# A change to a kernel

A Trainium2 kernel in raw Bass. Each change is traced through the code before it is run; then its result is given, and at the end why.

## The inputs

From the reference program:

~~~python
D_MODEL = 1024
BATCH = 1
SEQ = 1024
DEPTH = 2
DEC_BATCH = 8
DEC_SEQ = 8
PAST_LEN = 8192
PAGE_SIZE = 128
N_EVEN = (DEPTH + 1) // 2
N_ODD = DEPTH // 2
HEAD_DIM = 64
SB_HEADS = 8
SB_WIDTH = SB_HEADS * HEAD_DIM
SB_BLOCK = 128
SSM_WIDTH = D_MODEL // 2
SSM_GROUP = 16
SSM_GROUPS = SSM_WIDTH // SSM_GROUP
SSM_STATE = 64
DIL_PATTERNS = ((128, 1), (512, 4), (2048, 16))
DIL_HEADS = 4
DIL_WIDTH = DIL_HEADS * HEAD_DIM
DIL_BLOCK = 128
ML_HEADS = 4
ML_HEAD_DIM = 128
ML_WIDTH = ML_HEADS * ML_HEAD_DIM
ML_CHUNK = 64
D_FF = 4 * D_MODEL
ROPE_THETA = 10000.0
LN_EPS = 1e-5
DN_ALPHA = (2 * DEPTH) ** 0.25
DN_BETA = (8 * DEPTH) ** -0.25
EVEN_IN = 3 * SB_WIDTH + SSM_WIDTH
EVEN_OUT = SB_WIDTH + SSM_WIDTH
ODD_IN = 3 * len(DIL_PATTERNS) * DIL_WIDTH + 4 * ML_WIDTH + 2 * ML_HEADS
ODD_OUT = DIL_WIDTH + ML_WIDTH
kernel_name = "hybrid_sb_s5_dilated_mlstm_step"
~~~

The reference program's inputs, by name, type and shape:

~~~text
x_prompt: float32 [1, 1024, 1024]
x_sample: float32 [8, 8, 1024]
cache_sb_kv: float32 [1, 640, 128, 2, 8, 64]
state_ssm: float32 [1, 8, 2, 32, 64]
cache_dil0_kv: float32 [1, 8, 128, 2, 4, 64]
cache_dil1_kv: float32 [1, 8, 512, 2, 4, 64]
cache_dil2_kv: float32 [1, 8, 2048, 2, 4, 64]
state_mlstm_c: float32 [1, 8, 4, 128, 128]
state_mlstm_n: float32 [1, 8, 4, 128]
state_mlstm_m: float32 [1, 8, 4]
page_table: int32 [8, 64]
w_in_even: float32 [1, 1024, 2048]
w_out_even: float32 [1, 1024, 1024]
sb_bias: float32 [1, 8]
ssm_lambda_re: float32 [1, 32, 64]
ssm_lambda_im: float32 [1, 32, 64]
ssm_log_dt: float32 [1, 32]
ssm_b_re: float32 [1, 32, 64, 16]
ssm_b_im: float32 [1, 32, 64, 16]
ssm_c_re: float32 [1, 32, 16, 64]
ssm_c_im: float32 [1, 32, 16, 64]
ssm_d: float32 [1, 32, 16]
ssm_w_glu: float32 [1, 512, 512]
w_in_odd: float32 [1, 1024, 4360]
w_out_odd: float32 [1, 768, 1024]
mlstm_b_if: float32 [1, 2, 4]
ln_mix_g: float32 [2, 1024]
ln_mix_b: float32 [2, 1024]
ln_ffn_g: float32 [2, 1024]
ln_ffn_b: float32 [2, 1024]
ffn_w1: float32 [2, 1024, 4096]
ffn_w2: float32 [2, 4096, 1024]
~~~

## The kernel

This version passes the check below. Parts that the changes do not touch are left out, as marked.

~~~python
from contextlib import ExitStack
import numpy as np
import concourse.bass as bass
import concourse.mybir as mybir
F32 = mybir.dt.float32
I32 = mybir.dt.int32
F32R = mybir.dt.float32r
ALU = mybir.AluOpType
ACT = mybir.ActivationFunctionType
AX = mybir.AxisListType
P = 128
SEQ = 1024
DB, DS = 8, 8
NSMP = DB * DS
NT = SEQ + NSMP
D = 1024
KD = D // P
TT = 9
# ... lines 19 to 22 left out
SBH, HD = 8, 64
PAGE, NPAGES = 128, 64
# ... lines 25 to 46 left out
def load_exp_and_ln(nc):
    nc.scalar.add_instruction(mybir.InstLoadActFuncSet(name=nc.get_next_instruction_name(), act_func_set_id=EXP_AND_LN,
                                                       engine=mybir.EngineType.Activation, ins=[], outs=[]))
class Chain:
    def __init__(self, eng, sem, base=0):
        self.eng, self.sem, self.n, self.base = eng, sem, 0, base
    def __call__(self, ins):
        self.n += 1
        ins.then_inc(self.sem, 1)
# ... lines 56 to 71 left out
def norm_and_turn(K, tag, gain=None, bias=None, outs=None, parts=None):
# ... lines 73 to 75 left out
    with ExitStack() as ctx:
        sb = lambda name, shape: ctx.enter_context(nc.sbuf_tensor(f"{tag}_{name}", shape, F32))
# ... lines 78 to 84 left out
        with nc.Block() as block:
# ... lines 86 to 96 left out
            def _(v):
# ... lines 98 to 105 left out
                def normalise(t):
# ... lines 107 to 109 left out
                    v.tensor_scalar(K.x[0:r, t, :], K.x[0:r, t, :], agg[0:r, t, 0:1], rstd[0:r, t:t + 1],
                                    ALU.subtract, ALU.mult).then_inc(centred, 1)
# ... lines 112 to 115 left out
                def copy_out(t):
                    r = rows_of(t)
                    if low is not None:
                        for h in range(2):
                            v.wait_ge(high, 2 * t + h + 1)
                            f, cols = slice(4 * h, 4 * h + 4), slice(t * P, t * P + r)
                            v.tensor_tensor(low[:, f, cols], banks[(2 * t + h) % 4][:, :, 0:r], high_part[:, f, cols].bitcast(F32), ALU.subtract).then_inc(copied[h], 1)
# ... lines 123 to 176 left out
def project_even(K, T):
    nc, io = K.nc, K.io
    w_in = io["w_in_even"][0].rearrange("(k p) n -> p k n", p=P)
    with ExitStack() as ctx:
# ... lines 181 to 195 left out
        last = {s: max(i for i, u in enumerate(units) if u[0] == s) + 1 for s in range(4)}
# ... lines 197 to 211 left out
        with nc.Block() as block:
            @block.sync
            def _(sp):
                for s, (col, _) in enumerate(SLABS[:2]):
                    sp.dma_start(slab[s][:, :, :], w_in[:, :, col:col + 512]).then_inc(w_loaded[s], 16)
                for s in (2, 3):
                    sp.wait_ge(done, last[s - 2])
                    sp.dma_start(slab[s - 2][:, :, :], w_in[:, :, SLABS[s][0]:SLABS[s][0] + 512]).then_inc(w_loaded[s - 2], 16)
                for t in range(TT):
# ... lines 221 to 223 left out
                    for kind, src in (("kn", kn[0:r, t % 2, :]), ("v", T["v"][0:r, t, :])):
                        which, n = nth[(1, kind, t, 0, 512)]
                        sp.wait_ge(copied[which], n)
                        sp.dma_start(rows[:, 0 if kind == "kn" else 1, :], src).then_inc(
# ... lines 228 to 261 left out
def stick_prompt(K, T):
# ... lines 263 to 265 left out
    with ExitStack() as ctx:
        sb = lambda name, shape: ctx.enter_context(nc.sbuf_tensor("sp_" + name, shape, F32))
# ... lines 268 to 277 left out
        with nc.Block() as block:
# ... lines 279 to 360 left out
            def _(g):
                step = Chain(g, pool)
                g.wait_ge(loaded, 48)
                for u in range(NU):
                    ke = (units[u][1] + 1) * P
                    g.wait_ge(summed, u + 1)
                    step(g.tensor_tensor(z[:, u % 3, 0:ke], z[:, u % 3, 0:ke], l[:, u % 3, 0:ke], ALU.subtract))
# ... lines 368 to 394 left out
ROWS = SBH * DS
def stick_sample(K, T):
# ... lines 397 to 400 left out
    with ExitStack() as ctx:
        sb = lambda name, shape, dt=F32: ctx.enter_context(nc.sbuf_tensor("ss_" + name, shape, dt))
# ... lines 403 to 407 left out
        table = sb("table", [1, DB * NPAGES], I32)
        bias, cap, ones, carry, carry0 = sb("bias", [P, 1]), sb("cap", [P, 1]), sb("ones", [P, 1]), sb("carry", [P, 1]), sb("carry0", [P, 4])
        mask, zn, ln_, wnT = sb("mask", [P, 2, 4, NSMP]), sb("zn", [P, 4, NSMP]), sb("ln", [P, 4, NSMP]), sb("wnT", [NSMP, 4, P])
        newacc, hmask, sel, om = sb("newacc", [P, 4, HW]), sb("hmask", [P, HW]), sb("sel", [P, 2 * DS]), sb("om", [P, HW])
# ... lines 412 to 415 left out
        S = {n: K.sem("ss_" + n) for n in (
            "tab", "ld", "set", "qbd", "zn", "dve", "wn", "wnt", "wntc", "pvn", "newacc", "qcur", "k_turned", "logits",
            "z_ready", "capped", "exp1", "log1p", "summed", "arg", "weights", "w_turned", "wT_ready", "pv_done", "om",
            "sel", "out", "cap", "znc", "ne1", "nln", "nsum")}
        kv_loaded = [[K.sem(f"ss_kv{i}_{b}") for b in range(2)] for i in range(4)]
        k_copied = [K.sem("ss_kca"), K.sem("ss_kcv")]
        with nc.Block() as block:
            @block.sync
            def _(sp):
                sp.dma_start(table[:, :], io["page_table"].rearrange("b n -> (b n)").rearrange("(a n) -> a n", a=1)).then_inc(S["tab"], 16)
                for half in range(2):
                    for h in range(SBH):
                        p = half * ROWS + h * DS
                        sp.dma_start(bias[p:p + DS, :], io["sb_bias"][0, h:h + 1].partition_broadcast(DS)).then_inc(S["ld"], 16)
# ... lines 430 to 434 left out
                with sp.Fori(0, DB // 2) as i:
                    for s in range(STEPS):
                        sp.wait_ge(S["pv_done"], i * STEPS + s + 1)
                        for j in range(4):
                            at = (j // 2) * NPAGES + NPAGES - 2 - 2 * s + j % 2
                            page = sp.value_load(table[0:1, bass.ds(i * (2 * NPAGES) + at, 1)], min_val=0, max_val=n_pool - 1)
                            sp.dma_start(kv[s % 4][:, j, :], cache[bass.ds(page, 1), :, :]).then_inc(kv_loaded[s % 4][j // 2], 16)
            @block.tensor
            def _(pe):
# ... lines 444 to 463 left out
                with pe.Fori(0, DB // 2) as i:
# ... lines 465 to 514 left out
                    for c in range(4):
                        mm = pe.matmul(wb[:, 256 + c * 2 * DS:256 + (c + 1) * 2 * DS], om[:, c * P:(c + 1) * P], sel[:, :],
# ... lines 517 to 519 left out
            def _(v):
# ... lines 521 to 524 left out
                for j in range(4):
                    for hh in range(2):
                        lo, at = HD * hh, (2 * j + hh) * DS
                        v.tensor_copy(qbd[lo:lo + HD, :, j, at:at + DS],
# ... lines 529 to 543 left out
                step(v.tensor_tensor(flat(zn[:, :, :]), flat(zn[:, :, :]), flat(ln_[:, :, :]), ALU.subtract))
# ... lines 545 to 555 left out
                with v.Fori(0, DB // 2) as i:
# ... lines 557 to 590 left out
                    v.tensor_copy(K.xT[:, 0:4, bass.ds(SEQ + i * (2 * DS), 2 * DS)],
                                  wb[:, 256:256 + 8 * DS].rearrange("p (a b) -> p a b", a=4)).then_inc(S["out"], 1)
            @block.gpsimd
            def _(g):
                g.sem_inc(S["arg"], 2)
                with g.Fori(0, DB // 2) as i:
                    for s in range(STEPS):
                        g.wait_ge(S["summed"], i * STEPS + s + 1)
                        g.tensor_tensor(z[:, s % 2, :], z[:, s % 2, :], l[:, s % 2, :], ALU.subtract).then_inc(S["arg"], 1)
# ... lines 600 to 639 left out
SJ = SG * SS // P
TC = 128
# ... lines 642 to 648 left out
def state_space(K, T):
    nc, io = K.nc, K.io
    uT = T["uT"]
    with ExitStack() as ctx:
        sb = lambda name, shape, dt=F32: ctx.enter_context(nc.sbuf_tensor("s5_" + name, shape, dt))
# ... lines 654 to 657 left out
        cT = bpad
        cn = sb("cn", [P, 2, 4, 2, SS])
        E = sb("E", [P, 2, SJ, TC])
        tmp = sb("tmp", [P, 2, SJ * TC // 2])
# ... lines 662 to 665 left out
        with nc.Block() as block:
            @block.sync
            def _(sp):
                flat = lambda n: io[n][0].rearrange("g p -> (g p)").rearrange("(j p) -> p j", p=P)
                with nc.allow_non_contiguous_dma(reason="small"):
                    sp.dma_start(lam[:, 0, :], flat("ssm_lambda_re"), allow_slow_non_contiguous=True).then_inc(ld, 16)
                    sp.dma_start(lam[:, 1, :], flat("ssm_lambda_im"), allow_slow_non_contiguous=True).then_inc(ld, 16)
                    for half in range(2):
                        src = io["ssm_log_dt"][0].rearrange("(j a) -> a j", a=2)[half]
                        sp.dma_start(ldt[half * SS:(half + 1) * SS, :], src.partition_broadcast(SS), allow_slow_non_contiguous=True).then_inc(ld, 16)
# ... lines 676 to 684 left out
            (dt, lrdt, th, n_, red, mag, sn, cs_, ar, ai, den, rden, am1, t0, t1, gr, gi, ab) = (cf[:, k, :] for k in range(18))
# ... lines 686 to 695 left out
            def _(v):
# ... lines 697 to 727 left out
                tt(gr, t0, rden, ALU.mult)
                tt(t0, ai, lr, ALU.mult)
                tt(t1, am1, li, ALU.mult)
                tt(t0, t0, t1, ALU.subtract)
                tt(gi, t0, rden, ALU.mult)
                wide = lambda c: c.unsqueeze(2).to_broadcast([P, SJ, SC])
                tt(bb[:, 0], bn[:, 0], wide(gr), ALU.mult)
                tt(tmpb[:, :, :], bn[:, 1], wide(gi), ALU.mult)
                tt(bb[:, 0], bb[:, 0], tmpb[:, :, :], ALU.subtract)
                tt(bb[:, 1], bn[:, 1], wide(gr), ALU.mult)
                tt(tmpb[:, :, :], bn[:, 0], wide(gi), ALU.mult)
                tt(bb[:, 1], bb[:, 1], tmpb[:, :, :], ALU.add)
                step(v.memset(K.x[:, 0:4, :].rearrange("p a b -> p (a b)"), 0.0))
                for r in range(2):
                    for half in range(2):
                        lo = half * SS
                        for jj in range(4):
                            at = 32 * jj + SC * half
                            v.tensor_copy(bpad[lo:lo + SS, r, jj::4, at:at + SC], bb[lo:lo + SS, r, jj::4, :]).then_inc(own, 1)
                            step.n += 1
                v.wait_ge(own, step.n)
                v.sem_inc(pt, 100)
                step(v.tensor_copy(E[:, 0, :, 0:1], cs_.unsqueeze(2)))
                step(v.tensor_copy(E[:, 1, :, 0:1], sn.unsqueeze(2)))
                m = 1
                while m < TC:
                    er, ei = E[:, 0, :, 0:m], E[:, 1, :, 0:m]
                    lr_, li_ = (E[:, r, :, m - 1:m].to_broadcast([P, SJ, m]) for r in range(2))
                    ta, tb = (tmp[:, q, 0:SJ * m].rearrange("p (j m) -> p j m", j=SJ) for q in range(2))
                    tt(ta, er, lr_, ALU.mult)
                    tt(tb, ei, li_, ALU.mult)
                    tt(E[:, 0, :, m:2 * m], ta, tb, ALU.subtract)
                    tt(ta, er, li_, ALU.mult)
                    tt(tb, ei, lr_, ALU.mult)
                    tt(E[:, 1, :, m:2 * m], ta, tb, ALU.add)
                    m *= 2
                for r in range(2):
                    for j in range(SJ // 4):
                        n = r * 4 + j
                        v.wait_ge(pc, n + 1)
                        step(v.tensor_copy(bT[:, r, 4 * j:4 * j + 4, :], stt[n][:, :, :]))
                step(v.memset(K.x[:, 0:4, :].rearrange("p a b -> p (a b)"), 0.0))
                v.sem_inc(pt, 1)
                for r in range(2):
                    v.wait_ge(pc, 9 + r)
                    for half in range(2):
                        lo = half * SS
                        for jj in range(4):
                            at = 32 * jj + SC * half
                            step(v.tensor_scalar(cT[lo:lo + SS, r, jj::4, at:at + SC], stt[r][lo:lo + SS, :, at:at + SC],
                                                 1.0 if r == 0 else -1.0, None, ALU.mult))
                v.wait_ge(pc, 11)
                for r in range(2):
                    step(v.tensor_copy(h0[:, r], stt[2][:, :, :].rearrange("p a b -> p (a b)")[:, 0:2 * SJ * DB]
                                       .rearrange("p (j b r) -> p r j b", b=DB, r=2)[:, r]))
            @block.tensor
            def _(pe):
                pe.wait_ge(pt, 100)
                for r in range(2):
                    for j in range(SJ // 4):
                        for c in range(4):
                            mm = pe.transpose(stt[r * 4 + j][:, c, :], bpad[:, r, 4 * j + c, :], K.ident[:, :])
                        mm.then_inc(pc, 1)
                pe.wait_ge(pt, 101)
                for r in range(2):
                    for q in range(4):
                        mm = pe.transpose(stt[r][:, q, :], cn[:, r, q].rearrange("p a b -> p (a b)"), K.ident[:, :])
                    mm.then_inc(pc, 1)
                for j in range(SJ):
                    mm = pe.transpose(stt[2][:, :, :].rearrange("p a b -> p (a b)")[:, j * 2 * DB:(j + 1) * 2 * DB], h0n[:, j, :],
                                      K.ident[0:2 * DB, 0:2 * DB])
                mm.then_inc(pc, 1)
        T.update(mag=cf[:, 5, :], bT=bT, cT=cT, E=E, ssm_d=ssm_d, h0=h0)
        state_space_scan(K, T, stt, ctx)
def state_space_scan(K, T, bank, ctx):
    nc, io = K.nc, K.io
    uT, mag, bT, cT, E = T["uT"], T["mag"], T["bT"], T["cT"], T["E"]
    JG = 4
    NCH, NJG = SEQ // TC, SJ // JG
    units = [(c, g) for c in range(NCH) for g in range(NJG)]
    NU = len(units)
# ... lines 809 to 822 stand in the diff
    xin = [[flat(bank[2 * s + r]) for r in range(2)] for s in range(2)]
    y_bank = [flat(bank[4]), flat(bank[5])]
    SU = NJG
    all_units = units + [(NCH, g) for g in range(NJG)]
    NA = len(all_units)
    def span(c):
        return (c * TC, TC) if c < NCH else (SEQ, NSMP)
    def table(r, g, c):
        e = E[:, r, g * JG:(g + 1) * JG, :]
        return e if c < NCH else e[:, :, 0:DS].unsqueeze(2).to_broadcast([P, JG, DB, DS])
    def view(ap2d, c):
        n = span(c)[1]
        a = ap2d[:, 0:JG * n].rearrange("p (j t) -> p j t", j=JG)
        return a if c < NCH else a.rearrange("p j (b t) -> p j b t", b=DB)
    with nc.Block() as block:
        @block.tensor
        def _(pe):
            def inputs(u):
                c, g = all_units[u]
                t0, n = span(c)
                if u >= 2:
                    pe.wait_ge(rot, u - 1)
                for r in range(2):
                    for jj in range(JG):
                        j = g * JG + jj
                        mm = pe.matmul(xin[u % 2][r][:, jj * n:(jj + 1) * n], bT[:, r, j, :], uT[:, g, t0:t0 + n],
                                       start=True, stop=True)
                mm.then_inc(proj, 1)
            def outputs(u):
# ... lines 852 to 863 stand in the diff
                    inputs(s)
                if s >= 2:
                    outputs(s - 2)
            pe.wait_ge(lastc, NU)
            for r in range(2):
                mm = pe.transpose(bank[6][0:SJ, r, :], last[:, r, :], K.ident[:, :])
            mm.then_inc(tsem, 1)
            pe.wait_ge(lastc, NA)
            for q in range(4):
                if q == 1:
                    pe.wait_ge(yc, NA)
                b = bank[7] if q == 0 else bank[q]
                for jj in range(4):
                    mm = pe.transpose(b[0:2 * DB, jj, :], hs_last[:, 4 * q + jj].rearrange("p b r -> p (b r)"), K.ident[:, :])
                mm.then_inc(tsem, 1)
        @block.vector
        def _(v):
            step = Chain(v, dv)
            def rotate_in(u):
                c, g = all_units[u]
                n = JG * span(c)[1]
                v.wait_ge(proj, u + 1)
                if u >= 2:
                    v.wait_ge(scn, u - 1)
                ir, ii = view(xin[u % 2][0], c), view(xin[u % 2][1], c)
                er, ei = table(0, g, c), table(1, g, c)
                o_r, o_i, t = view(xr[:, u % 2, 0, :], c), view(xr[:, u % 2, 1, :], c), view(ta[:, :], c)
                v.tensor_tensor(o_r, ir, er, ALU.mult).then_inc(dv, 1)
                step.n += 1
                step(v.tensor_tensor(t, ii, ei, ALU.mult))
                step(v.tensor_tensor(o_r, o_r, t, ALU.add))
                v.tensor_tensor(o_i, ii, er, ALU.mult).then_inc(dv, 1)
                step.n += 1
                step(v.tensor_tensor(t, ir, ei, ALU.mult))
                v.tensor_tensor(o_i, o_i, t, ALU.subtract).then_inc(rot, 1)
                v.wait_ge(rot, u + 1)
            def scan(u):
                c, g = all_units[u]
                if u >= 2:
                    v.wait_ge(st, u - 1)
                if c < NCH:
                    if u >= NJG:
                        v.wait_ge(lastc, u - NJG + 1)
                    for r in range(2):
                        for jj in range(JG):
                            j = g * JG + jj
                            ins = v.tensor_tensor_scan(hg[:, u % 2, r, jj * TC:(jj + 1) * TC], mag[:, j:j + 1].to_broadcast([P, TC]),
                                                       xr[:, u % 2, r, jj * TC:(jj + 1) * TC],
                                                       0.0 if c == 0 else last[:, r, j:j + 1], ALU.mult, ALU.add)
                            if r == 1 and jj == JG - 1:
                                ins.then_inc(scn, 1)
                            else:
                                ins.then_inc(dv, 1)
                                step.n += 1
                    v.wait_ge(dv, step.n)
                else:
                    js = slice(g * JG, (g + 1) * JG)
                    for r in range(2):
                        first = view(xr[:, u % 2, r, :], c)[:, :, :, 0]
                        t = tg_s[:, :, :]
                        step(v.tensor_tensor(t, T["h0"][:, r, js, :], mag[:, js].unsqueeze(2).to_broadcast([P, JG, DB]), ALU.mult))
                        step(v.tensor_tensor(first, first, t, ALU.add))
                    step(v.tensor_copy(r0[:, :, :], mag[:, js].unsqueeze(2).to_broadcast([P, JG, NSMP])))
                    step(v.memset(r0[:, :, :].rearrange("p j (b t) -> p j b t", b=DB)[:, :, :, 0], 0.0))
                    n = JG * NSMP
                    for r in range(2):
                        ins = v.tensor_tensor_scan(hg[:, u % 2, r, 0:n], r0[:, :, :].rearrange("p a b -> p (a b)"), xr[:, u % 2, r, 0:n],
                                                   0.0, ALU.mult, ALU.add)
                        if r:
                            ins.then_inc(scn, 1)
# ... lines 934 to 939 stand in the diff
                v.wait_ge(yd, u + 1)
                v.scalar_tensor_tensor(K.xT[:, 4 + g, t0:t0 + n], uT[:, g, t0:t0 + n], T["ssm_d"][:, g:g + 1],
                                       y_bank[u % 2][:, 0:n], ALU.mult, ALU.add).then_inc(yc, 1)
            tg_s = ctx.enter_context(nc.sbuf_tensor("sc_tgs", [P, JG, DB], F32))
            for s in range(NA + 2):
                if s < NA:
                    rotate_in(s)
# ... lines 947 to 952 stand in the diff
                v.wait_ge(tsem, 2 + q)
                v.tensor_copy(outs[:, 4 * q:4 * q + 4, :], (bank[7] if q == 0 else bank[q])[0:2 * DB, :, :]).then_inc(osem, 1)
        @block.gpsimd
        def _(g_):
            step = Chain(g_, pl)
            for u in range(NA):
                c, g = all_units[u]
                n = span(c)[1]
                g_.wait_ge(scn, u + 1)
                if u >= 2:
# ... lines 963 to 983 stand in the diff
            sp.wait_ge(osem, 5)
            for r in range(2):
                sp.dma_start(io["ssm_prompt"][0, 0, r].rearrange("g p -> (g p)").rearrange("(j p) -> j p", p=P), outp[:, r, :]).then_inc(sto, 16)
            sp.dma_start(io["ssm_sample"][0].rearrange("b r g p -> (b r) (g p)"), outs[:, :, :].rearrange("r j p -> r (j p)")).then_inc(sto, 16)
            sp.wait_ge(sto, 48)
def gate_and_project(K, T):
    nc, io = K.nc, K.io
    with ExitStack() as ctx:
        sb = lambda name, shape: ctx.enter_context(nc.sbuf_tensor("gp_" + name, shape, F32))
        wg, sq, y = sb("wg", [P, 4, 512]), sb("sq", [P, 4, NT]), sb("y", [P, 4, NT])
        banks = [ctx.enter_context(nc.psum_tensor(f"gp_b{i}", [P, 512], F32)) for i in range(8)]
        ld, xs, gd, sg, gs, done, fin = (K.sem("gp_" + n) for n in ("ld", "xs", "gd", "sg", "gs", "done", "fin"))
        units = [(f, n0, nn) for f in range(4) for n0, nn in N_SLICES]
        with nc.Block() as block:
            @block.sync
            def _(sp):
                sp.dma_start(wg[:, :, :], io["ssm_w_glu"][0].rearrange("(k p) n -> p k n", p=P)).then_inc(ld, 16)
            @block.vector
            def _(v):
                step = Chain(v, K.sem("gp_dv"))
                for f in range(4):
                    g = K.xT[:, 4 + f, :]
                    step(v.tensor_tensor(sq[:, f, :], g, g, ALU.mult))
                    step(v.tensor_scalar(sq[:, f, :], sq[:, f, :], GELU_A, 1.0, ALU.mult, ALU.add))
                    v.tensor_tensor(sq[:, f, :], sq[:, f, :], g, ALU.mult).then_inc(xs, 1)
                for f in range(4):
                    v.wait_ge(sg, f + 1)
                    v.tensor_tensor(y[:, f, :], K.xT[:, 4 + f, :], sq[:, f, :], ALU.mult).then_inc(gd, 1)
                v.wait_ge(gd, 4)
                for i, (f, n0, nn) in enumerate(units):
                    v.wait_ge(gs, i + 1)
                    v.tensor_tensor(K.xT[:, 4 + f, n0:n0 + nn], y[:, f, n0:n0 + nn], sq[:, f, n0:n0 + nn], ALU.mult).then_inc(fin, 1)
            @block.scalar
            def _(a):
                for f in range(4):
                    a.wait_ge(xs, f + 1)
                    a.activation(sq[:, f, :], sq[:, f, :], ACT.Sigmoid, scale=float(GELU_B)).then_inc(sg, 1)
                a.wait_ge(gd, 4)
                for i, (f, n0, nn) in enumerate(units):
                    a.wait_ge(done, i + 1)
                    a.activation(sq[:, f, n0:n0 + nn], banks[i % 8][:, 0:nn], ACT.Sigmoid).then_inc(gs, 1)
            @block.tensor
            def _(pe):
                pe.wait_ge(ld, 16)
                pe.wait_ge(gd, 4)
                for i, (f, n0, nn) in enumerate(units):
                    if i >= 8:
                        pe.wait_ge(gs, i - 7)
                    for k in range(4):
                        mm = pe.matmul(banks[i % 8][:, 0:nn], wg[:, k, f * P:(f + 1) * P], y[:, k, n0:n0 + nn],
                                       start=(k == 0), stop=(k == 3))
                    mm.then_inc(done, 1)
def project_out(K, tag, w_out, kt, reload):
    nc, io = K.nc, K.io
    with ExitStack() as ctx:
        w = ctx.enter_context(nc.sbuf_tensor(tag + "_w", [P, kt, D], F32))
        banks = [ctx.enter_context(nc.psum_tensor(f"{tag}_b{i}", [P, 512], F32)) for i in range(8)]
        x_loaded = [K.sem(f"{tag}_x{t}") for t in range(TT)] if reload else None
        w_loaded, done, added = K.sem(tag + "_wl"), K.sem(tag + "_dn"), K.sem(tag + "_ad")
        with nc.Block() as block:
            @block.sync
            def _(sp):
                sp.dma_start(w[:, :, :], w_out.rearrange("(k p) n -> p k n", p=P)).then_inc(w_loaded, 16)
                if reload:
                    for t in range(TT):
                        src = io["x_prompt"][0, t * P:(t + 1) * P, :] if t < TT - 1 else io["x_sample"].rearrange("b s d -> (b s) d")
                        sp.dma_start(K.x[0:rows_of(t), t, :], src).then_inc(x_loaded[t], 16)
            @block.tensor
            def _(pe):
                pe.wait_ge(w_loaded, 16)
                for u in range(2 * TT):
                    t, r = u // 2, rows_of(u // 2)
                    if u >= 8:
                        pe.wait_ge(added, u - 7)
                    for k in range(kt):
                        mm = pe.matmul(banks[u % 8][0:r, :], K.xT[:, k, t * P:t * P + r], w[:, k, (u % 2) * 512:(u % 2 + 1) * 512],
                                       start=(k == 0), stop=(k == kt - 1))
                    mm.then_inc(done, 1)
            @block.vector
            def _(v):
# ... lines 1064 to 1072 left out
NTP = TT * P
THIRDS = [(0, 364), (364, 364), (728, 360)]
def feed_forward(K, tag, layer, xH, xL):
# ... lines 1076 to 1078 left out
    KF = FC // P
# ... lines 1080 to 1082 left out
    with ExitStack() as ctx:
        sb = lambda name, shape, dt=F32: ctx.enter_context(nc.sbuf_tensor(f"{tag}_{name}", shape, dt))
# ... lines 1085 to 1088 left out
        hh, hl = (sb(n, [P, 2, KF, NTP], F32R) for n in ("hh", "hl"))
# ... lines 1090 to 1092 left out
        up, relu, squared, h_high, h_split, down, added, scaled, padded = (
            K.sem(f"{tag}_{n}") for n in ("up", "relu", "sq", "hh", "hl", "dn", "add", "scl", "pad"))
        w1_high, w2_high, w1_split, w2_split = (K.sem(f"{tag}_{n}") for n in ("w1h", "w2h", "w1s", "w2s"))
        def steps(body, last):
            def run(eng):
# ... lines 1098 to 1102 left out
                if last:
                    last(NFC // 2 - 1, 2)
# ... lines 1105 to 1108 left out
        with nc.Block() as block:
            @block.sync
            def _(sp):
# ... lines 1112 to 1127 left out
                def last(i, c):
                    sp.wait_ge(w2_split, count(i, c, 1, -1))
                    load_w2(i, c - 1)
                steps(body, last)(sp)
            @block.tensor
            def _(pe):
# ... lines 1134 to 1148 left out
                def go_down(i, c):
# ... lines 1150 to 1152 left out
                    for u in range(DOWN):
                        ts, cs = slice(u // 2 * P, (u // 2 + 1) * P), slice(u % 2 * 512, (u % 2 + 1) * 512)
                        pe.wait_ge(added, count(i, c, DOWN, u + 1))
                        products(dn_b[(c * DOWN + u) % 4][:, :],
                                 [((hh[:, s, k, ts], hl[:, s, k, ts]), (w2h[:, k, cs], w2l[:, k, cs])) for k in range(KF)]).then_inc(down, 1)
# ... lines 1158 to 1164 left out
            def _(a):
# ... lines 1166 to 1174 left out
                def body(i, c):
                    if not first(i, c):
                        high_w2(i, c - 1, count(i, c, 32, 16))
                    for u in range(UP + 1):
# ... lines 1179 to 1184 left out
                        if u >= 1:
# ... lines 1186 to 1189 left out
                            a.activation(hh[:, c % 2, f, n0:n0 + nn], h[:, (u - 1) % HSLOTS, 0:nn], ACT.Copy).then_inc(h_high, 1)
# ... lines 1191 to 1194 left out
            def _(g):
                def body(i, c):
                    for u in range(UP):
                        f, (n0, nn) = u // 3, THIRDS[u % 3]
                        g.wait_ge(h_high, count(i, c, UP, u + 1))
                        g.tensor_tensor(hl[:, c % 2, f, n0:n0 + nn], h[:, u % HSLOTS, 0:nn],
                                        hh[:, c % 2, f, n0:n0 + nn].bitcast(F32), ALU.subtract).then_inc(h_split, 1)
                steps(body, None)(g)
            @block.vector
            def _(v):
                v.memset(h[:, 0, 0:P], 0.0).then_inc(scaled, 1)
                v.wait_ge(scaled, 1)
                for part in (hh, hl):
                    v.tensor_copy(part[:, :, :, NT:NTP], h[:, 0, 0:NTP - NT].unsqueeze(1).unsqueeze(1).to_broadcast([P, 2, KF, NTP - NT])).then_inc(padded, 1)
# ... lines 1209 to 1213 left out
                def low_w(high_done, low, high, done, i, c):
                    v.wait_ge(high_done, count(i, c, 1, 1))
                    v.tensor_tensor(flat(low[:, :, :]), raw[:, :], flat(high[:, :, :]).bitcast(F32), ALU.subtract).then_inc(done, 1)
# ... lines 1217 to 1237 left out
                def last(i, c):
                    low_w(w2_high, w2l, w2h, w2_split, i, c - 1)
                    add(i, c - 1, range(DOWN))
                steps(body, last)(v)
# ... lines 1242 to 1250 left out
    step = tile_step(g)
    r, at = t * P // (SEQ // step), t * P % (SEQ // step)
    return slice(at * step + r, (at + P - 1) * step + r + 1, step)
def dilated_project(K, G, g):
# ... lines 1255 to 1259 left out
    with ExitStack() as ctx:
        sb = lambda name, shape: ctx.enter_context(nc.sbuf_tensor(tag + name, shape, F32))
# ... lines 1262 to 1282 left out
        with nc.Block() as block:
            @block.sync
            def _(sp):
                sp.dma_start(w[:, :, :], w_in).then_inc(ld, 16)
                sp.dma_start(rope[:, :, :, :], io["c_rope"][g]).then_inc(ld, 16)
                for t in range(TT):
                    for part, dst in stores(t):
                        sp.wait_ge(rotated, t + 1)
                        sp.dma_start(dst[:, 0, :], qk[part, t % 2, DW:2 * DW]).then_inc(k_stored[t % 2], 16)
                        sp.wait_ge(v_copied, t + 1)
                        sp.dma_start(dst[:, 1, :], vd[part, t, :]).then_inc(v_stored, 16)
# ... lines 1294 to 1327 left out
            def _(v):
                v.wait_ge(ld, 32)
                for t in range(TT):
# ... lines 1331 to 1335 left out
                    for n, dst in ((0, a_), (1, b_)):
                        ins = v.tensor_tensor(dst[0:r, t % 2, :].rearrange("p (h x) -> p h x", x=HD // 2), halves,
                                              rope[0:r, t, n, :].unsqueeze(1).to_broadcast([r, 4 * DILH, HD // 2]), ALU.mult)
                    ins.then_inc(products, 1)
            @block.gpsimd
            def _(p):
                for t in range(TT):
# ... lines 1343 to 1350 left out
                    p.tensor_tensor(o[:, :, 0], a4[:, :, 0], b4[:, :, 1], ALU.subtract)
# ... lines 1352 to 1365 left out
def dilated_prompt(K, G, g):
# ... lines 1367 to 1370 left out
    before = [tile_tokens(g, t).start >= tile_step(g) for t in range(NTL)]
    with ExitStack() as ctx:
        sb = lambda name, shape: ctx.enter_context(nc.sbuf_tensor(tag + name, shape, F32))
# ... lines 1374 to 1382 left out
        with nc.Block() as block:
# ... lines 1384 to 1426 left out
            def _(v):
                step = Chain(v, dv)
                v.wait_ge(ld, 16)
                for t in range(NTL + 1):
                    if t < NTL:
# ... lines 1432 to 1436 left out
                        v.scalar_tensor_tensor(zt, z_b[t % 2][:, :, lo:], HD ** -0.5,
                                               mask[:, lo:].unsqueeze(1).to_broadcast([P, DILH, 2 * P - lo]),
# ... lines 1439 to 1441 left out
                        step(v.tensor_tensor(zt, zt, m[:, t % 2, :].unsqueeze(2).to_broadcast([P, DILH, 2 * P - lo]), ALU.subtract))
                        v.sem_inc(m_ready, 1)
                    if t >= 1:
# ... lines 1445 to 1448 left out
                        v.tensor_tensor(z[:, u % 2, :, lo:], z[:, u % 2, :, lo:],
                                        rl[:, u % 2, :].unsqueeze(2).to_broadcast([P, DILH, 2 * P - lo]), ALU.mult).then_inc(probs, 1)
# ... lines 1451 to 1456 left out
            def _(a):
                load_exp_and_ln(nc)
                for t in range(NTL + 2):
# ... lines 1460 to 1473 left out
                    if t < NTL:
# ... lines 1475 to 1478 left out
                        for h in range(DILH):
                            ins = a.activation(z[:, t % 2, h, lo:], z[:, t % 2, h, lo:], ACT.Exp, accum_out=l[:, t % 2, h:h + 1])
                        ins.then_inc(exps, 1)
def dilated_sample(K, G, g):
# ... lines 1483 to 1486 left out
    C = min(dil, DS)
    NQ = DS // C
    NK = P + NSMP
    rows = io[f"cache_dil{g}_kv"][0].rearrange("b (n r) s h d -> b n r s (h d)", r=dil)
    scratch = nc.dram_tensor(tag + "q", (NSMP, DW), F32, kind="Internal").ap()
    with ExitStack() as ctx:
        sb = lambda name, shape: ctx.enter_context(nc.sbuf_tensor(tag + name, shape, F32))
        kc, qb, prod = sb("kc", [P, 3, C, DW]), sb("qb", [P, 2, DS * DW]), sb("prod", [P, 2, DS * DW])
        s_ = sb("s", [P, DB, DS, DILH])
# ... lines 1496 to 1505 left out
        ld, q_out, mult, red, pe1, dv, e_, lg, pe2, pc, pe3, oc, fin, pe0 = (
            K.sem(tag + n) for n in ("ld", "qo", "mu", "red", "pe1", "dv", "e", "lg", "pe2", "pc", "pe3", "oc", "fin", "pe0"))
        kl, ql = [K.sem(f"{tag}kl{i}") for i in range(3)], [K.sem(f"{tag}ql{i}") for i in range(2)]
        with nc.Block() as block:
            @block.sync
            def _(sp):
                sp.dma_start(scratch, qs[:, :]).then_inc(q_out, 16)
                sp.dma_start(mask[:, :], io["c_dmask"][g]).then_inc(ld, 16)
                for n in range(2 * DB):
# ... lines 1515 to 1521 left out
                    if n < DB:
# ... lines 1523 to 1526 left out
                        src = scratch[b * DS:(b + 1) * DS, :].rearrange("s e -> (s e)")
                        sp.dma_start(qb[:, n % 2, :], src.partition_broadcast(P)).then_inc(ql[n % 2], 16)
            @block.gpsimd
            def _(p):
                for b in range(DB):
# ... lines 1532 to 1536 left out
                    p.tensor_tensor(q4(prod), q4(qb), kc[:, b % 3].unsqueeze(1).to_broadcast([P, NQ, C, DW]), ALU.mult).then_inc(mult, 1)
            @block.tensor
            def _(pe):
# ... lines 1540 to 1560 left out
                for b in range(DB):
                    n = DB + b
                    pe.wait_ge(kl[n % 3], 16 * (n // 3 + 1))
                    for c in range(C):
                        for pair in range(2):
                            at = slice(b * DS + c, (b + 1) * DS, C)
# ... lines 1567 to 1570 left out
            def _(v):
# ... lines 1572 to 1579 left out
                wide = lambda x, n: x.unsqueeze(2).to_broadcast([NSMP, DILH, n])
                for half in range(2):
                    v.scalar_tensor_tensor(z[:, 2 * half:2 * half + 2, P:NK], n_b[half][:, :, :], HD ** -0.5,
                                           mask[:, P:NK].unsqueeze(1).to_broadcast([NSMP, 2, NSMP]), ALU.mult, ALU.add)
                step(v.scalar_tensor_tensor(z[:, :, 0:P], c_b[:, :, :], HD ** -0.5, mask[:, 0:P].unsqueeze(1).to_broadcast([NSMP, DILH, P]),
                                            ALU.mult, ALU.add))
                step(v.tensor_reduce(m[:, :], z[:, :, :], AX.X, ALU.max))
                step(v.tensor_tensor(z[:, :, :], z[:, :, :], wide(m[:, :], NK), ALU.subtract))
# ... lines 1588 to 1598 left out
            def _(a):
                load_exp_and_ln(nc)
                a.wait_ge(dv, 3)
                for h in range(DILH):
                    ins = a.activation(z[:, h, :], z[:, h, :], ACT.Exp, accum_out=l[:, h:h + 1])
                ins.then_inc(e_, 1)
# ... lines 1605 to 1613 left out
def dilated_combine(K, G):
    nc, io = K.nc, K.io
    oT, lse, cT = G["oT"], G["lseT"], G["cT"]
    with ExitStack() as ctx:
        sb = lambda name, shape: ctx.enter_context(nc.sbuf_tensor("dc_" + name, shape, F32))
# ... lines 1619 to 1622 left out
        with nc.Block() as block:
# ... lines 1624 to 1627 left out
            def _(v):
# ... lines 1629 to 1631 left out
                for g in range(3):
                    step(v.tensor_tensor(lse[g][:, :], lse[g][:, :], mx[:, :], ALU.subtract))
# ... lines 1634 to 1640 left out
                for i, (pair, n0, nn) in enumerate(units):
                    v.wait_ge(br, i + 1)
                    b = [banks[3 * (i % 2) + g] for g in range(3)]
                    c = cT[:, pair, n0:n0 + nn]
# ... lines 1645 to 1664 left out
MH, MD = 4, 128
# ... lines 1666 to 1669 left out
def mlstm_rows(K, G):
# ... lines 1671 to 1673 left out
    with ExitStack() as ctx:
        sb = lambda name, shape: ctx.enter_context(nc.sbuf_tensor("mr_" + name, shape, F32))
        wif, bif, selh = sb("wif", [P, KD, 2, MH]), sb("bif", [MH, 2]), sb("selh", [MH, MH, P])
        reset, x, l, B, g_, d0 = (sb(n, [MH, NT]) for n in ("reset", "x", "l", "B", "g", "d0"))
        gs, before, end_m, ends, one, m_out, wo = (sb(n, [MH, NSMP]) for n in ("gs", "bf", "em", "ends", "one", "mo", "wo"))
# ... lines 1679 to 1682 left out
        def chunks(ap, n):
            return (ap[:, 0:SEQ].rearrange("p (c t) -> p c t", t=P), ap[:, SEQ:NT].rearrange("p (c t) -> p c t", t=DS))[n]
        with nc.Block() as block:
# ... lines 1686 to 1714 left out
            def _(v):
# ... lines 1716 to 1728 left out
                step(v.tensor_tensor_scan(B[:, :], reset[:, :], x[:, :], 0.0, ALU.mult, ALU.subtract))
                for n, (n0, nn) in enumerate(N_SLICES):
                    step(v.scalar_tensor_tensor(g_[:, n0:n0 + nn], banks[n][0:MH, 0:nn], bif[:, 0:1], B[:, n0:n0 + nn], ALU.add, ALU.subtract))
                step(v.tensor_copy(d0[:, P:SEQ:P], B[:, P - 1:SEQ - P:P]))
                step(v.tensor_tensor_scan(Mrow[:, 0:SEQ], d0[:, 0:SEQ], g_[:, 0:SEQ], 0.0, ALU.add, ALU.max))
                step(v.memset(d0[:, SEQ:NT:DS], NEG))
                step(v.tensor_copy(gs[:, :], g_[:, SEQ:NT]))
                step(v.tensor_tensor(gs[:, ::DS], gs[:, ::DS], before[:, NCK:NE], ALU.max))
                step(v.tensor_tensor_scan(Mrow[:, SEQ:NT], d0[:, SEQ:NT], gs[:, :], 0.0, ALU.add, ALU.max))
                for dst, src in ((end_m, Mrow), (ends, B)):
                    step(v.tensor_copy(dst[:, 0:NCK], src[:, P - 1:SEQ:P]))
                    step(v.tensor_copy(dst[:, NCK:NE], src[:, SEQ + DS - 1:NT:DS]))
# ... lines 1741 to 1744 left out
                step(v.tensor_tensor(wo[:, 0:NE], before[:, 0:NE], end_m[:, 0:NE], ALU.subtract))
                for n, (c0, c1, w) in enumerate(((0, NCK, P), (NCK, NE, DS))):
                    wide = lambda ap: ap[:, c0:c1].unsqueeze(2).to_broadcast([MH, c1 - c0, w])
                    step(v.tensor_tensor(chunks(x, n), wide(before), chunks(Mrow, n), ALU.subtract))
                    step(v.tensor_tensor(chunks(d0, n), chunks(g_, n), wide(end_m), ALU.subtract))
# ... lines 1750 to 1760 left out
            def _(a):
# ... lines 1762 to 1767 left out
                a.activation(R[0:MH, :], g_[:, :], ACT.Copy).then_inc(ac, 1)
# ... lines 1769 to 1772 left out
def mlstm_project(K, G):
# ... lines 1774 to 1780 left out
    which = [0 if u[1] == "g" or i % 2 == 0 else 1 for i, u in enumerate(units)]
    nth = [sum(1 for j in range(i + 1) if which[j] == which[i]) for i in range(len(units))]
    last = [max(i for i, u in enumerate(units) if u[0] == s) + 1 for s in range(4)]
    upto = lambda w, kind: max(nth[i] for i, u in enumerate(units) if u[1] == kind and which[i] == w)
    with ExitStack() as ctx:
# ... lines 1786 to 1798 left out
        with nc.Block() as block:
            @block.sync
            def _(sp):
                for s, (_, col) in enumerate(SLABS):
                    if s >= 2:
                        sp.wait_ge(done, last[s - 2])
# ... lines 1805 to 1854 left out
def mlstm_prompt(K, G):
# ... lines 1856 to 1859 left out
    W = MD + 1
    with ExitStack() as ctx:
        sb = lambda name, shape: ctx.enter_context(nc.sbuf_tensor("mc_" + name, shape, F32))
        CT, selh, mask = sb("CT", [P, MH, W]), sb("selh", [MH, MH, P]), sb("mask", [P, P])
        e, pT, kw, hg = (sb(n, [P, 2, P]) for n in ("e", "pT", "kw", "hg"))
# ... lines 1865 to 1870 left out
        ld, sc, ex, er, pr, nd, hr, ht, hc, kwr, ud, cu, dv, fin, c_done, sto, c0 = (
            K.sem("mc_" + n) for n in ("ld", "sc", "ex", "er", "pr", "nd", "hr", "ht", "hc", "kw", "ud", "cu", "dv", "fin", "cd", "sto", "c0"))
        masked = K.sem("mc_masked")
        with nc.Block() as block:
# ... lines 1875 to 1883 left out
            def _(pe):
# ... lines 1885 to 1892 left out
                def values(u):
                    c, h = units[u]
                    t = slice(c * P, (c + 1) * P)
                    if u >= 2:
                        pe.wait_ge(er, u - 1)
# ... lines 1898 to 1907 left out
                def turn(u):
# ... lines 1909 to 1911 left out
                    pe.transpose(h_b[u % 2][:, :], hg[:, u % 2, :], K.ident[:, :]).then_inc(ht, 1)
# ... lines 1913 to 1927 left out
            def _(v):
# ... lines 1929 to 1942 left out
                def outputs(u):
# ... lines 1944 to 1947 left out
                    v.tensor_tensor(n, n, n_b[u % 2][:, 0, :], ALU.add).then_inc(er, 1)
                    v.wait_ge(er, u + 1)
# ... lines 1950 to 1958 left out
                    v.scalar_tensor_tensor(hg[:, u % 2, :], n[:, 0:MD], f, og[:, c, h * MD:(h + 1) * MD], ALU.mult, ALU.mult).then_inc(hr, 1)
# ... lines 1960 to 1984 left out
def mlstm_sample(K, G):
    nc, io = K.nc, K.io
    mqT, mkT, kn, ve, og, Mrow, cols, wold = (G[n] for n in ("mqT", "mkT", "kn", "ve", "og", "Mrow", "cols", "wold"))
    W, L = MD + 1, TT - 1
    with ExitStack() as ctx:
        sb = lambda name, shape: ctx.enter_context(nc.sbuf_tensor("ms_" + name, shape, F32))
# ... lines 1991 to 1994 left out
        e, pT, hg, nm, den = sb("e", [NSMP, NSMP]), sb("pT", [NSMP, NSMP]), sb("hg", [NSMP, P]), sb("nm", [NSMP, W]), sb("den", [NSMP, 2])
# ... lines 1996 to 2006 left out
        with nc.Block() as block:
# ... lines 2008 to 2027 left out
            def _(pe):
                pe.wait_ge(ld, 64)
                pe.transpose(h_b[:, 0:DB * MH], nraw[:, :], K.ident[0:DB * MH, 0:DB * MH]).then_inc(nin, 1)
                for h in range(MH):
# ... lines 2032 to 2061 left out
                    pe.transpose(h_b[:, 0:NSMP], hg[:, :], K.ident[0:NSMP, 0:NSMP]).then_inc(ht, 1)
# ... lines 2063 to 2071 left out
            def _(p):
# ... lines 2073 to 2075 left out
                for h in range(MH):
                    if h >= 1:
                        p.wait_ge(nd, h)
                    for b in range(DB):
                        ins = p.tensor_copy(qm[:, b, b * DS:(b + 1) * DS], mqT[:, h, SEQ + b * DS:SEQ + (b + 1) * DS])
                    ins.then_inc(pre, 1)
# ... lines 2082 to 2085 left out
                    p.tensor_tensor(kwm[:, :, :], kn[0:NSMP, L, h * MD:(h + 1) * MD].unsqueeze(1).to_broadcast([NSMP, DB, P]),
                                    wsm[:, :].unsqueeze(2).to_broadcast([NSMP, DB, P]), ALU.mult).then_inc(kr, 1)
# ... lines 2088 to 2112 left out
            def _(v):
                step = Chain(v, dv)
                v.wait_ge(ld, 64)
                for h in range(MH):
# ... lines 2117 to 2131 left out
                    v.scalar_tensor_tensor(hg[:, :], nm[:, 0:MD], f, og[0:NSMP, L, h * MD:(h + 1) * MD], ALU.mult, ALU.mult).then_inc(hr, 1)
                    c = CT[:, h % 2, :, :]
                    step(v.tensor_tensor(c, c, wold[:, h, NCK:NE].unsqueeze(2).to_broadcast([P, DB, W]), ALU.mult))
# ... lines 2135 to 2141 left out
def program(nc, io, stop=None):
    with ExitStack() as ctx:
# ... lines 2144 to 2148 left out
        with ExitStack() as even:
            uT = even.enter_context(nc.sbuf_tensor("uT", [P, 4, NT], F32))
            with ExitStack() as attn:
                T = {"uT": uT}
                T["qTs"] = even.enter_context(nc.sbuf_tensor("qTs", [P, 4, NSMP], F32))
                T["kTs"] = even.enter_context(nc.sbuf_tensor("kTs", [P, 4, NSMP], F32))
                T["vs"] = even.enter_context(nc.sbuf_tensor("vs", [NSMP, 512], F32))
                for n in ("qT", "kT"):
                    T[n] = attn.enter_context(nc.sbuf_tensor(n, [P, 4, NT], F32))
                T["v"] = attn.enter_context(nc.sbuf_tensor("v_sb", [P, TT, 512], F32))
# ... lines 2159 to 2189 left out
        G = {"cT": odd.enter_context(nc.sbuf_tensor("cT", [P, 2, NT], F32))}
# ... lines 2191 to 2201 left out
        if stop == "dil":
            debug(K, G["cT"][:, :, :])
# ... lines 2204 to 2228 left out
def keep_dilated(K, G):
    nc = K.nc
    done = K.sem("kd")
    with nc.Block() as block:
        @block.vector
        def _(v):
            v.tensor_copy(K.xT[:, 0:2, :], G["cT"][:, :, :]).then_inc(done, 1)
# ... lines 2236 to 2260 left out
def constants():
# ... lines 2262 to 2266 left out
    p, q = np.arange(P), np.arange(P) % DS
    key_b, key_j = np.arange(NSMP) // DS, np.arange(NSMP) % DS
    ok = np.stack([(key_b[None, :] == (2 * bp + p // ROWS)[:, None]) & (key_j[None, :] < q[:, None]) for bp in range(4)], 1)
    c["c_smask"] = np.stack([ok.astype(np.float32), np.where(ok, 0, NEG).astype(np.float32)])
    c["c_hmask"] = ((p % ROWS // DS)[:, None] == (np.arange(SBH * HD) // HD)[None, :]).astype(np.float32)
    c["c_sel"] = ((p // ROWS * DS + q)[:, None] == np.arange(2 * DS)[None, :]).astype(np.float32)
    inv = (10000.0 ** (-np.arange(0, HD, 2, dtype=np.float64) / HD)).astype(np.float32)
    rope = np.zeros((3, P, TT, 2, HD // 2), np.float32)
    for g, (_, dil) in enumerate(WINDOWS):
        step = tile_step(g)
        order = np.arange(SEQ).reshape(SEQ // step, step).T.reshape(-1)
        pos = np.zeros(TT * P, np.float32)
        pos[:SEQ], pos[SEQ:NT] = order, PAST + np.arange(NSMP) % DS
# ... lines 2280 to 2284 left out
    i, b = np.arange(NSMP) % DS, np.arange(NSMP) // DS
    dmask = []
    for _, dil in WINDOWS:
        cls = min(dil, DS)
# ... lines 2289 to 2294 left out
    reset[:, SEQ::DS] = 0
# ... lines 2296 to 2323 left out
~~~

## The check

Each version is built for the chip and then run in the instruction-level simulator with its race detector on. The run must end, and the outputs must be finite and agree with the reference within bounds. A version can fail by a data race, a semaphore race, a deadlock, NaN or inf, wrong values, a read of memory that it has not written, or a refusal by the build. The simulator fills memory that was never written with NaN and refuses most reads of bytes that still belong to an earlier tile.

## Change 1, to the kernel above

~~~diff
--- before.py
+++ after.py
@@ -809,14 +809,15 @@
     sb = lambda name, shape, dt=F32: ctx.enter_context(nc.sbuf_tensor("sc_" + name, shape, dt))
     xr = sb("xr", [P, 2, 2, JG * TC])
     hg = sb("hg", [P, 2, 2, JG * TC])
-    hh = sb("hh", [P, 2, 2, JG * TC])
-    ta, tg = sb("ta", [P, JG * TC]), sb("tg", [P, JG * TC])
+    hh = sb("hh", [P, 2, 4, JG * TC])
+    ta = sb("ta", [P, JG * TC])
     last = sb("last", [P, 2, SJ])
     r0 = sb("r0", [P, JG, NSMP])
     hs_last = sb("hsl", [P, SJ, DB, 2])
     outp = sb("outp", [SJ, 2, P])
     outs = sb("outs", [2 * DB, SJ, P])
     zs = K.sem
+    back = zs("sc_back")
     proj, rot, scn, st, yd, yc, dv, pl, lastc = (zs("sc_" + n) for n in ("proj", "rot", "scn", "st", "yd", "yc", "dv", "pl", "last"))
     tsem, osem, sto = zs("sc_t"), zs("sc_o"), zs("sc_sto")
     flat = lambda b: b[:, :, :].rearrange("p a b -> p (a b)")
@@ -852,12 +853,13 @@
                 c, g = all_units[u]
                 t0, n = span(c)
                 pe.wait_ge(st, u + 1)
+                pe.wait_ge(back, u + 1)
                 if u >= 2:
                     pe.wait_ge(yc, u - 1)
                 for jj in range(JG):
-                    for r in range(2):
-                        mm = pe.matmul(y_bank[u % 2][:, 0:n], cT[:, r, g * JG + jj, :], hh[:, u % 2, r, jj * n:(jj + 1) * n],
-                                       start=(jj == 0 and r == 0), stop=(jj == JG - 1 and r == 1))
+                    for q in range(4):
+                        mm = pe.matmul(y_bank[u % 2][:, 0:n], cT[:, q // 2, g * JG + jj, :], hh[:, u % 2, q, jj * n:(jj + 1) * n],
+                                       start=(jj == 0 and q == 0), stop=(jj == JG - 1 and q == 3))
                 mm.then_inc(yd, 1)
             for s in range(NA + 2):
                 if s < NA:
@@ -934,6 +936,20 @@
                             v.wait_ge(scn, u + 1)
                         else:
                             step(ins)
+            def rotate_back(u):
+                c, g = all_units[u]
+                v.wait_ge(scn, u + 1)
+                if u >= 2:
+                    v.wait_ge(lastc, u - 1)
+                out, h_i, e_i = view(hh[:, u % 2, 1, :], c), view(hg[:, u % 2, 1, :], c), table(1, g, c)
+                if c < NCH:
+                    v.scalar_tensor_tensor(out, h_i, -1.0, e_i, ALU.mult, ALU.mult).then_inc(back, 1)
+                    return
+                for jj in range(JG):
+                    ins = v.scalar_tensor_tensor(out[:, jj], h_i[:, jj], -1.0, e_i[:, jj], ALU.mult, ALU.mult)
+                    if jj < JG - 1:
+                        step(ins)
+                ins.then_inc(back, 1)
             def keep(u):
                 c, g = all_units[u]
                 t0, n = span(c)
@@ -947,6 +963,8 @@
                     scan(s)
                 if s >= 2:
                     keep(s - 2)
+                if s < NA:
+                    rotate_back(s)
             v.wait_ge(tsem, 1)
             v.tensor_copy(outp[:, :, :], bank[6][0:SJ, 0:2, :]).then_inc(osem, 1)
             for q in range(4):
@@ -963,21 +981,21 @@
                     g_.wait_ge(yd, u - 1)
                 gr, gi = view(hg[:, u % 2, 0, :], c), view(hg[:, u % 2, 1, :], c)
                 er, ei = table(0, g, c), table(1, g, c)
-                o_r, o_i, t = view(hh[:, u % 2, 0, :], c), view(hh[:, u % 2, 1, :], c), view(tg[:, :], c)
-                step(g_.tensor_tensor(o_r, gr, er, ALU.mult))
-                step(g_.tensor_tensor(t, gi, ei, ALU.mult))
-                step(g_.tensor_tensor(o_r, o_r, t, ALU.subtract))
-                step(g_.tensor_tensor(o_i, gr, ei, ALU.mult))
-                step(g_.tensor_tensor(t, gi, er, ALU.mult))
-                step(g_.tensor_tensor(o_i, o_i, t, ALU.add))
+                part = [view(hh[:, u % 2, q, :], c) for q in range(4)]
+                g_.tensor_tensor(part[0], gr, er, ALU.mult).then_inc(pl, 1)
+                g_.tensor_tensor(part[2], gr, ei, ALU.mult).then_inc(pl, 1)
+                g_.tensor_tensor(part[3], gi, er, ALU.mult).then_inc(pl, 1)
+                g_.wait_ge(pl, step.n + 3)
+                step.n += 3
                 g_.sem_inc(st, 1)
+                g_.wait_ge(back, u + 1)
                 js = slice(g * JG, (g + 1) * JG)
                 for r in range(2):
-                    src = view(hh[:, u % 2, r, :], c)
+                    a, b = part[2 * r], part[2 * r + 1]
                     if c < NCH:
-                        step(g_.tensor_copy(last[:, r, js].unsqueeze(2), src[:, :, TC - 1:TC]))
+                        step(g_.tensor_tensor(last[:, r, js].unsqueeze(2), a[:, :, TC - 1:TC], b[:, :, TC - 1:TC], ALU.add))
                     else:
-                        step(g_.tensor_copy(hs_last[:, js, :, r].unsqueeze(3), src[:, :, :, DS - 1:DS]))
+                        step(g_.tensor_tensor(hs_last[:, js, :, r].unsqueeze(3), a[:, :, :, DS - 1:DS], b[:, :, :, DS - 1:DS], ALU.add))
                 g_.sem_inc(lastc, 1)
         @block.sync
         def _(sp):
~~~

### Trace

**Step 1. The hunks.**
- Allocations: `hh` grows from `[P, 2, 2, 512]` to `[P, 2, 4, 512]`, `tg` goes, and semaphore `back` is new.
- PE `outputs(u)`: it adds a wait on `back`. There are now 16 matmuls per unit into `y_bank[u % 2]`, with `cT[:, q // 2]` and `hh` part `q`.
- Vector: `rotate_back(u)` writes `hh[:, u % 2, 1]` from `hg[:, u % 2, 1]` and `E`. It waits on `scn` and `lastc`, and increments `back` (and `dv` in sample units).
- Vector loop: `rotate_back(s)` follows `keep(s - 2)`.
- GpSimd: three products go to parts 0, 2 and 3. Then come `st`, a wait on `back`, adds into `last` or `hs_last`, and `lastc`.

**Step 2. Sizes.** `SJ` = 16 by the 16-group loop shape (2048 states / 128), `JG` = 4, `NCH` = 8, `NJG` = 4, `NU` = 32, `NA` = 36. A part is 4 × 128 = 512 floats, and a sample unit uses 4 × 64 = 256 of them. Part index `q` runs 0..3 within 4. `hh` goes from 8 KiB to 16 KiB and `tg` gives back 2 KiB, so growth is 6 KiB per partition. Several allocations (654-657, and `K`'s own) are left out, so the exact total cannot be formed. A rough count with `K.x` 36 KiB, `K.xT` 34 KiB, `uT` 17 KiB, the tables and the scan buffers comes near 196 KiB against 208 KiB, with `bpad` read as a view of `K.x` as the memset before its fill suggests. The rough figure leaves room but does not prove it.

**Step 3. Is the arithmetic the same?** The old code formed o_r = gr·er − gi·ei and o_i = gr·ei + gi·er. Now part 0 = gr·er, part 1 = (gi·−1)·ei, part 2 = gr·ei and part 3 = gi·er. PE uses `cT[:, 0]` for q = 0, 1 and `cT[:, 1]` for q = 2, 3. The state adds use `part[2 * r]` and `part[2 * r + 1]`. Both sums match. `start` is true only at jj = 0, q = 0 and `stop` only at jj = 3, q = 3, so there is one accumulation group in one bank. `n` is at most 128 columns.

**Step 4. Shapes of the new operands.** A prompt `rotate_back` takes `[P, 4, 128]` for all three operands. A sample table is `[P, 4, 8, 8]` with a zero step over b. Indexing `[:, jj]` leaves `[P, 8, 8]` for `out`, `h_i` and `e_i`. The GpSimd add has `last[...].unsqueeze(2)` as `[P, 4, 1]` against `a[:, :, 127:128]`. For samples it is `[P, 4, 8, 1]` against `[..., 7:8]`. All operands are in SBUF, so GpSimd touches no PSUM.

**Step 5. Does `rotate_back(u)` read finished `hg`?** `scan(u)` in the prompt waits only on `dv`, while its last instruction increments `scn`. `v.wait_ge(scn, u + 1)` in `rotate_back` covers that last scan. For u = 0 it waits 1, and for u = 35 it waits 36.

**Step 6. May it overwrite `hh[:, u % 2, 1]`?** The earlier readers are PE `outputs(u - 2)` and the GpSimd adds of u − 2. At s = u, `keep(u - 2)` runs first and contains `v.wait_ge(yd, u + 1)` with its own u, hence `yd` ≥ u − 1, after the PE read. GpSimd's reads finish before `g_.sem_inc(lastc, 1)`, because each add goes through `step`. `v.wait_ge(lastc, u - 1)` asks for units 0..u − 2. At u = 2 the values are `yd` ≥ 1 and `lastc` ≥ 1. Both readers are covered.

**Step 7. GpSimd's own writes.** The three products write separate parts and read only `hg` and `E`, so none needs another's result. Each increments `pl`, and `g_.wait_ge(pl, step.n + 3)` waits for all. Then `step.n += 3` keeps the later chain in line. From step.n = 0 the wait is 3, and the two adds bring 4 and 5, so the next unit waits 8. The removed intermediate waits guarded `t`, `o_r` and `o_i`, which the product chain no longer re-reads. The slot's PE readers are held by `g_.wait_ge(yd, u - 1)`. `sem_inc(st)` is a sequencer action but follows the completed wait.

**Step 8. Who reads part 1, and when?** PE waits `back` ≥ u + 1 before the matmuls, and GpSimd waits the same before its adds. In a sample unit the first three slices are waited through `step` on `dv`, and only the fourth increments `back`, so `back` = u + 1 means all four landed. Only Vector increments `back`, once per unit. The waits are monotone, and no foreign increment can meet them.

**Step 9. Can `scan(u + 2)` overwrite `hg` under a reader?** It waits `st` ≥ u + 1, which follows GpSimd's three products. `rotate_back(u)` is a new reader of `hg[:, u % 2, 1]`, and no wait on `back` stands on Vector. Is that open? The writer is on the same Vector queue. Between them stand `rotate_in(u + 1)`, `scan(u + 1)` and `rotate_in(u + 2)`, each with completed `dv` or `rot` waits on later instructions. The Trainium skill's TensorE page describes Vector's queue as strict FIFO, and its VectorE page warns that stale results arise for a read after a write. Here the direction is a read followed by a write. Later operations have been seen complete in between, so the old read is over. This is the thinnest order in the change.

**Step 10. Does `last` keep its order?** `scan(u)` waits `lastc` ≥ u − 3, which means unit u − 4 has stored the same group. The next write of that group, in GpSimd unit u, comes after `scn` ≥ u + 1. For u = 4 `lastc` ≥ 1 is needed.

**Step 11. Is there a cycle?** Take s = 10. `rotate_in(10)` needs PE `inputs(10)`, which follows `outputs(7)`. That needs `back` ≥ 8, given at Vector's iteration 7. `scan(10)` needs `st` ≥ 9 from GpSimd unit 8, and unit 7 before it needed `back` ≥ 8. `keep(8)` needs `yd` ≥ 9, so `outputs(8)` needs `back` ≥ 9, given in iteration 8. `rotate_back(10)` needs `lastc` ≥ 9, so unit 8 needs `back` ≥ 9, again given. At the tail, s = 36 and 37 run only `keep`, and `back` already reaches 36. PE's `lastc` ≥ 36 is then met, and no edge points forward.

**Step 12. Names.** `back` is made after `zs = K.sem`. The only printed users of `tg` were in the rewritten GpSimd block, and `tg_s` is another tensor.

**Step 13. Weighing.** No fault was found. The riskiest new access is the `hg` read in `rotate_back(u)` ahead of `scan(u + 2)`, closed by the Vector queue's order and the completed `dv` waits between. The new overwrite of part 1 is closed by `v.wait_ge(lastc, u - 1)` and `keep`'s `yd` wait. The unseen space total leaves a small doubt. The version is expected to pass.

Verdict before the run: it passes the check (chance of passing: 86 in 100).

### Result

The version passed the check.

## Why change 1 passed

A near version failed with a data race:

~~~text
RaceCondition: Single-core race (core 0)
WRITE(sc_hh) without proper synchronization with prior op READ(sc_hh) which is Pool instruction #265, but this WRITE is only synchronized with Pool instructions through #264.
Prior Instruction I-12340 :  PL TensorTensor wait:S[sc_back]>=1 out=[dt.float32@sc_last_set:[[32, 128], [1, 4]]] in=[dt.float32@sc_hh_set+127:[[4096, 128], [128, 4]], dt.float32@sc_hh_set+639:[[4096, 128], [128, 4]]] op=AluOpType.add  update:S[sc_pl]++1
[cut]
~~~

From that version to this one:

~~~diff
--- before.py
+++ after.py
@@ -940,4 +940,6 @@
                 c, g = all_units[u]
                 v.wait_ge(scn, u + 1)
+                if u >= 2:
+                    v.wait_ge(lastc, u - 1)
                 out, h_i, e_i = view(hh[:, u % 2, 1, :], c), view(hg[:, u % 2, 1, :], c), table(1, g, c)
                 if c < NCH:
~~~

Part 1 of `hh` now has a Vector writer, while both PE and GpSimd read it. The easiest break is slot reuse: `rotate_back(u)` overwrites the slot of unit u − 2, whose part 1 GpSimd still reads in its state add.

Vector's other waits stop short of that add. `scan(2)` waits `st` ≥ 1, and `g_.sem_inc(st, 1)` stands before `g_.wait_ge(back, u + 1)` and before the adds. `keep(0)` waits `yd` ≥ 1, which covers the PE reader only. From u = 4, `v.wait_ge(lastc, u - NJG + 1)` reaches only unit u − 4.

The line that holds is `v.wait_ge(lastc, u - 1)`: at u = 2 it asks for 1, and `g_.sem_inc(lastc, 1)` follows both adds.

The near version lacks exactly this wait. Its message names the add with `sc_back` ≥ 1, so unit 0, reading `sc_hh` at +127 and +639 = 512 + 127, the last columns of parts 0 and 1. The write was ordered only through Pool #264, the third product (the `g_.sem_inc(st, 1)` that Vector waits for follows its completed wait), and the reader is #265. The message does not print the writer; it is likely `rotate_back(2)`. The rule, a write by one engine needs proper synchronization with another engine's prior read of the same bytes, comes from the message.

The trace in hindsight. The forecast was right, and step 6 decided it with the true cause.
Step 2, "the 16-group loop shape": there are 512 / 16 = 32 groups; `SJ` = 32 × 64 / 128 = 16 still holds.
Step 5, "waits only on `dv`": prompt `scan(u)` also waits `st` ≥ u − 1 from u = 2 and `lastc` ≥ u − 3 from u = 4. Its finding about the last `scn` instruction stands.
Step 2's 196 KiB was a guess over left-out allocations; the pass settles that the kernel fits, not that figure. Steps 6, 7 and 8 rest on the left-out rest of `Chain.__call__`. For step 9, the checker accepted `hg` reuse with Vector's completed `dv` and `rot` waits between; this settles nothing about the chip.

To carry over. When one product of a shared buffer moves to another engine, list every reader of the reused slot and check that the new writer waits on a semaphore raised after the last read, not on one raised earlier in the same unit, such as `st` here.
